# A change to a kernel

A Trainium2 kernel in raw Bass. Each change is traced through the code before it is run; then its result is given, and at the end why.

## The inputs

From the reference program:

~~~python
D_MODEL = 1024
BATCH = 1
SEQ = 512
DEPTH = 1
D_PLE = 256
HEAD_DIM = 64
ROPE_DIM = HEAD_DIM // 4
ROPE_THETA = 500000.0
N_HEADS_A = 8
N_HEADS_B = 8
WIDTH_A = N_HEADS_A * HEAD_DIM
WIDTH_B = N_HEADS_B * HEAD_DIM
N_IDX_HEADS = 8
IDX_DIM = 64
TOPK_MAX = 256
Q_BLOCK = 128
EPS = 1e-6
NEG = -1e30
SPLITS = (WIDTH_A, HEAD_DIM, HEAD_DIM, WIDTH_A,
          N_IDX_HEADS * IDX_DIM, IDX_DIM, N_IDX_HEADS,
          WIDTH_B, WIDTH_B, WIDTH_B, N_HEADS_B, WIDTH_B)
D_IN = sum(SPLITS)
ROPE_THETA_2 = 10000.0
BLOCK = 128
SWA_HEADS = 8
SWA_KV_HEADS = 2
SWA_GROUP = SWA_HEADS // SWA_KV_HEADS
WINDOW = 128
MLA_HEADS = 8
MLA_NOPE_DIM = 64
MLA_ROPE_DIM = 32
MLA_V_DIM = 64
MLA_QK_DIM = MLA_NOPE_DIM + MLA_ROPE_DIM
Q_LORA_RANK = 384
KV_LORA_RANK = 256
D_FF = -(-8 * D_MODEL // (3 * 256)) * 256
IN_WIDTH = int(sum(IN_SIZES))
IN_OFFSETS = [int(v) for v in np.cumsum(IN_SIZES)[:-1]]
_drawn_inputs = setup_inputs
def setup_inputs(seed=0):
    out = dict(first_inputs(seed))
    for name, value in second_inputs(seed + 1).items():
        if name != "x":
            out[name + "_2"] = value
    return out
def setup_inputs(seed=0):
    import zlib
    import numpy as np
    out = dict(_drawn_inputs(seed))
    spreads = {}
    factors = {'g_post': 4.427,
     'g_ple': 4.707,
     'mix_norm_g_2': 8.0,
     'swa_sinks_2': 182.463,
     'q_norm_g_2': 8.0,
     'kv_norm_g_2': 8.0,
     'ffn_norm_g_2': 5.708,
     'final_norm_g_2': 23.931}
    for name, (base, spread) in spreads.items():
        noise = np.random.default_rng([zlib.crc32(name.encode()), seed]).standard_normal(out[name].shape)
        drawn = base * np.exp(spread * noise) if base else spread * noise
        out[name] = __import__('jax').numpy.asarray(drawn.astype(out[name].dtype))
    for name, factor in factors.items():
        out[name] = (out[name] * factor).astype(out[name].dtype)
    return out
~~~

## The kernel

This version passes the check below. Parts that the changes do not touch are left out, as marked.

~~~python
from contextlib import ExitStack
import numpy as np
import concourse.bass as bass
from concourse import mybir
F32 = mybir.dt.float32
F32R = mybir.dt.float32r
BF16 = mybir.dt.bfloat16
ALU = mybir.AluOpType
ACT = mybir.ActivationFunctionType
P = 128
S = 512
NB = S // P
D = 1024
KD = D // P
DH = 64
H = 8
# ... lines 17 to 62 left out
    for n, half, freqs in (
        ("1", 8, f(500000.0) ** (-np.arange(8, dtype=f) / f(8))),
        ("2", 32, f(10000.0) ** (-np.arange(0, 64, 2, dtype=f) / f(64))),
        ("3", 16, f(10000.0) ** (-np.arange(0, 32, 2, dtype=f) / f(32))),
    ):
# ... lines 68 to 71 left out
def halves_apart():
    head, half, f = np.meshgrid(np.arange(H), np.arange(2), np.arange(DH // 2), indexing="ij")
    at = S // 2 * (head // 4) + P * half + DH // 2 * (head % 4) + f
# ... lines 75 to 82 left out
def plan_weights():
# ... lines 84 to 103 left out
    unit("ga", D, 4, [(w1, O_GA, WA)])
    unit("qa", D, 4, [(w1, O_QA, WA)])
    unit("gb", D, 4, [(w1, O_GB, WA)])
# ... lines 107 to 116 left out
    unit("sq", D, 4, [("w_swa_q", 0, 512)])
    unit("skv", D, 8, [(w2, O2_KV, 256)])
# ... lines 119 to 125 left out
    unit("ukv", KVR, 2, [("w_ukv_2", DH, DH)], H)
# ... lines 127 to 132 left out
        unit(f"wp{i}", D, 4, [("w_out_2", 512 * i, 512)])
    for i in range(DFF // 256):
        unit(f"f{i}", D, 4, [("w_gate_2", 256 * i, 256), ("w_up_2", 256 * i, 256)])
# ... lines 136 to 142 stand in the diff
        self.name, self.index = name, index
        self.units = [(h, b) for h in range(H) for b in range(NB)]
        self.keys = keys
# ... lines 146 to 152 left out
ATT = {n: Attn(n, i, k) for i, (n, k) in enumerate((("fox", causal_keys), ("dsa", causal_keys),
                                                    ("swa", band_keys), ("mla", causal_keys)))}
NU = NB * H
SIDE = {"fox": ("ga", "qa"), "dsa": ("m0", "m1"), "swa": ("n0", "n1"), "mla": ("n2", "n3")}
# ... lines 157 to 231 left out
def build(nc, dram, out):
    ctx = ExitStack()
    with ctx:
        def sb(name, shape, dt=F32):
            return ctx.enter_context(nc.sbuf_tensor(name, shape, dt))
        def sem(name):
            return ctx.enter_context(nc.semaphore(name))
        def place(name, offset, shape, dt=F32):
            with ExitStack() as st:
                if offset:
                    st.enter_context(nc.sbuf_tensor("below_" + name, [P, int(offset * 256)], F32))
                return st.enter_context(nc.sbuf_tensor(name, shape, dt))
# ... lines 244 to 267 left out
        sq = sb("sq", [P, 2, S])
# ... lines 269 to 296 left out
        sgM = [place(f"sgM{i}", at, [P, NB, S]) for i, at in enumerate((123, 0, 8, 92))]
# ... lines 298 to 303 left out
        yA, yB = place("yA", 72, [P, KD, S]), place("yB", 88, [P, KD, S])
        zH, zL = place("zH", 115, [P, NB, S], F32R), [place(f"zL{i}", at, [P, 2, S], F32R) for i, at in enumerate((16, 36))]
        z_hi1 = [t[:, j, :] for t in (zH, uH) for j in range(NB)]
# ... lines 307 to 313 stand in the diff
        kd2 = place("kd2", 60, [P, 2, 2, NB, P], F32R)
        skS = place("skS", 68, [P, 2, 2, S], F32R)
        vsS = place("vsS", 76, [P, 2, NB, 2, DH], F32R)
# ... lines 317 to 332 left out
        gates2 = ([sgN0[:, j, :] for j in range(NB)] + [sgN1[:, j, :] for j in range(NB)]
                  + [sq[:, 0, :], sq[:, 1, :], ssum[:], sgN2[:]] + [sgN3[:, j, :] for j in range(NB)])
# ... lines 335 to 352 left out
        w_landed = [sem(f"w_landed{i}") for i in range(2)]
        w_hi_ready, w_lo_ready, w_used = sem("w_hi_ready"), sem("w_lo_ready"), sem("w_used")
# ... lines 355 to 362 left out
        roped = sem("roped")
# ... lines 364 to 372 left out
        split_hi, split_lo, v_lo_ready = sem("split_hi"), sem("split_lo"), sem("v_lo_ready")
# ... lines 374 to 380 left out
        x_new, y_ready = sem("x_new"), sem("y_ready")
# ... lines 382 to 386 left out
        fin_bias, fin_inv = sem("fin_bias"), sem("fin_inv")
        half_scaled = [sem(f"half_scaled{i}") for i in range(2)]
        dve_step, act_step = sem("dve_step"), sem("act_step")
# ... lines 390 to 396 stand in the diff
            return ((tQ, tK), (oddQ, oddK))[j % 2][part][:, :].bitcast(F32R)
        def pair_lo(part, j):
            return (qbT, kbT)[part][:, j, :].bitcast(F32R)
# ... lines 400 to 412 left out
        def wait_used(eng, c):
            if c in LAST_OF:
                wait_filled(eng, LAST_OF[c], len(USE[LAST_OF[c]]) - 1)
            else:
                eng.wait_ge(w_used, sum(1 for i in range(c + 1) if i not in LAST_OF))
# ... lines 418 to 424 left out
        def p_views(a, i, pt, part):
            h, b = a.units[i]
            at = [p_place(a, h, kb, b) for kb in p_order(a, h, b)]
            step = at[1] - at[0] if len(at) > 1 else 1
            return pt[:, part, at[0]:at[-1] + 1:step, :]
        def t_view(a, i):
# ... lines 431 to 436 stand in the diff
            steps_ready, chunks_ready = ((qi_hi, w_hi_ready), (qi_lo, w_lo_ready))[part_]
            if k % 4 == 3:
                eng.wait_ge(chunks_ready, k // 4 + 1)
            else:
                eng.wait_ge(steps_ready, 3 * (k // 4) + k % 4 + 1)
        def qi_done(ins, part_, k):
            steps_ready, chunks_ready = ((qi_hi, w_hi_ready), (qi_lo, w_lo_ready))[part_]
# ... lines 444 to 449 left out
        landed, total = [], [0, 0]
        for c, (per, _, ps, _) in enumerate(CHUNKS):
            total[c % 2] += sum(16 * (per if heads > 1 else 1) for _, _, _, _, _, heads in ps) if c >= 2 else 0
            landed.append(total[c % 2])
        block = ctx.enter_context(nc.Block())
        @block.sync
        def _(sp_):
            sp_.dma_start(gv[:], dram["gains"]).then_inc(gains_landed, 16)
            xv = dram["xT"].rearrange("(k p) t -> p k t", p=P)
            def load(c):
                if c >= 2:
                    sp_.wait_ge(w_hi_ready, c - 1)
                    sp_.wait_ge(w_lo_ready, c - 1)
                per, n, ps, _ = CHUNKS[c]
                v = w_view(w_raw, c)
                for arr, r0, c0, w, off, heads in ps:
                    if heads > 1:
                        for k in range(per):
                            rows = dram[arr][0, r0 + k * P:r0 + (k + 1) * P, :].rearrange("p (h d) -> p h d", h=heads)
                            sp_.dma_start(v[:, k, :].rearrange("p (h d) -> p h d", h=heads),
                                          rows[:, :, c0:c0 + w]).then_inc(w_landed[c % 2], 16)
                        continue
                    src = dram[arr][0, r0:r0 + per * P, c0:c0 + w].rearrange("(k p) n -> p k n", p=P)
                    sp_.dma_start(v[:, :, off:off + w], src).then_inc(w_landed[c % 2], 16)
            def load_cum(h):
                sp_.dma_start(cB[:, h % 2, :], cum_dram[h:h + 1, :].broadcast_to([P, S])).then_inc(cum_landed[h % 2], 16)
            def stack_head(h):
                sp_.wait_ge(pair_hi_ready, 2 * (h // 2) + 2)
                sp_.wait_ge(pair_lo_ready, 2 * (h // 2) + 2)
                r = slice(DH * (h % 2), DH * (h % 2) + DH)
                hi, lo = ([f(p, h // 2)[r, :] for p in range(2)] for f in (pair_hi, pair_lo))
                for dst, top, bottom in ((fQ[:, h % 2, :], hi[0], lo[0]), (fK[:, h % 2, 0, :], hi[1], hi[1]),
                                         (fK[:, h % 2, 1, :], lo[1], lo[1])):
                    sp_.dma_start(dst[0:DH].bitcast(F32), top.bitcast(F32)).then_inc(head_landed[h % 2], 16)
                    sp_.dma_start(dst[DH:P].bitcast(F32), bottom.bitcast(F32)).then_inc(head_landed[h % 2], 16)
            arr, _, c0, w, _, _ = CHUNKS[0][2][0]
            for i in range(len(X_PIECES)):
                a, b = X_PIECES[i]
                sp_.dma_start(xT[:, a:b, :], xv[:, a:b, :]).then_inc(x_landed[i], 16)
                a, b = W_PIECES[i]
                src = dram[arr][0, a * P:b * P, c0:c0 + w].rearrange("(k p) n -> p k n", p=P)
                dst = w_raw[:, a // 4, 512 * (a % 4):512 * (a % 4) + 512 * (b - a)]
# ... lines 492 to 509 stand in the diff
                    sp_.dma_start(cst[:], dram["cst"][:, P:]).then_inc(cst_landed, 16)
                if c == UNITS["vb"][0]:
                    wait_emptied(sp_, "cum", 0)
                    sp_.dma_start(cum_dram, cT[:, :]).then_inc(cum_stored, 16)
                    sp_.wait_ge(cum_stored, 16)
                    for h in range(2):
                        load_cum(h)
                if c == UNITS["ga"][0] + 1:
                    for h in range(2):
                        stack_head(h)
                if c == UNITS["qa"][0]:
                    for h in range(2, H):
                        wait_emptied(sp_, "fox.l", NB * (h - 1) - 1)
                        load_cum(h)
                        stack_head(h)
                if c == UNITS["wo0"][0] + 1:
                    sp_.wait_ge(u_lo_ready, 16)
                    sp_.dma_start(xT[:], xv).then_inc(x_back, 16)
                if c == UNITS["ya0"][0]:
                    sp_.wait_ge(u_lo_ready, 8)
                    sp_.dma_start(pr[:], dram["pT"].rearrange("(k p) t -> p k t", p=P)).then_inc(p_landed, 16)
                if c == UNITS["skv"][0]:
                    sp_.wait_ge(x_new, 16)
                    sp_.dma_start(x_dram, xT[:].rearrange("p k t -> p (k t)")).then_inc(x_stored, 16)
                    wait_filled(sp_, "wo1", NB - 1)
                    sp_.dma_start(rot[:].rearrange("p c t -> p (c t)"), dram["rot"]).then_inc(rot_landed, 16)
                if c == UNITS["za0"][0]:
                    wait_emptied(sp_, "mla.o", H - 1)
                    sp_.dma_start(xT[:].rearrange("p k t -> p (k t)"), x_dram).then_inc(x_back, 16)
                if c == UNITS["down"][0] + 4:
                    sp_.wait_ge(ff_lo, NF)
                    sp_.dma_start(gfin[:], dram["final_norm_g_2"].broadcast_to([P, D])).then_inc(small_landed, 16)
            for b in range(NB):
                for half in (1, 0):
                    at = slice(S * half, S * half + S)
                    sp_.wait_ge(half_scaled[half], b + 1)
                    sp_.dma_start(out[0, b * P:(b + 1) * P, at], xr[:, b, at]).then_inc(stored, 16)
            sp_.wait_ge(stored, 32 * NB)
        @block.gpsimd
        def _(pool):
# ... lines 550 to 552 left out
            def lo_through(c_end):
                for c in range(next_chunk[0], min(c_end + 1, len(CHUNKS))):
                    n = CHUNKS[c][0] * CHUNKS[c][1]
                    if c == UNITS["pg0"][0] + 1:
                        pool.wait_ge(x_new, 5)
# ... lines 558 to 568 stand in the diff
                        continue
                    pool.wait_ge(w_hi_ready, c + 1)
                    pool.tensor_tensor(out=w_lo[:, c % 2, 0:n], in0=w_raw[:, c % 2, 0:n],
                                       in1=w_hi[:, c % 2, 0:n].bitcast(F32), op=ALU.subtract).then_inc(w_lo_ready, 1)
# ... lines 573 to 579 left out
            def lo_quarter(c, q):
                n = CHUNKS[c][0] * CHUNKS[c][1] // 4
                at = slice(q * n, q * n + n)
                if q == 0:
                    pool.wait_ge(w_hi_ready, c + 1)
                ins = pool.tensor_tensor(out=w_lo[:, c % 2, at], in0=w_raw[:, c % 2, at],
                                         in1=w_hi[:, c % 2, at].bitcast(F32), op=ALU.subtract)
# ... lines 587 to 589 left out
            def scale_rows(name, sc_):
                a = ATT[name]
                for i in range(NU):
# ... lines 593 to 599 left out
                    for n, at in enumerate(SIDE_LO[name]):
                        if i in at:
                            lo_quarter(UNITS[SIDE[name][1]][0] + n, at.index(i))
# ... lines 603 to 605 left out
            def split_pair(j):
                for p, t in enumerate((qbT, kbT)):
                    pool.wait_ge(pair_hi_ready, 2 * j + p + 1)
                    pool.tensor_tensor(out=pair_lo(p, j), in0=t[:, j, :], in1=pair_hi(p, j).bitcast(F32),
                                       op=ALU.subtract).then_inc(pair_lo_ready, 1)
            def split_head(h, parts=(0, 1)):
                for p in parts:
                    t, m_, n = ((mqT, mQ, MQK), (mkT, mK, DH))[p]
                    pool.wait_ge(mla_hi_ready, 2 * h + p + 1)
                    pool.tensor_tensor(out=m_[0:n, h % 2, 1, :], in0=t[0:n, h, :],
                                       in1=m_[0:n, h % 2, 0, :].bitcast(F32), op=ALU.subtract).then_inc(mla_lo_ready, 1)
# ... lines 617 to 635 left out
        def _(act):
            nxt = [2]
            def hi_through(c_end):
                for c in range(nxt[0], min(c_end + 1, len(CHUNKS))):
                    n = CHUNKS[c][0] * CHUNKS[c][1]
                    act.wait_ge(w_landed[c % 2], landed[c])
                    if c >= 2:
                        wait_used(act, c - 2)
                    act.activation(w_hi[:, c % 2, 0:n], w_raw[:, c % 2, 0:n], ACT.Copy).then_inc(w_hi_ready, 1)
                    nxt[0] = c + 1
# ... lines 646 to 652 left out
            def square(n, j, src):
                if summed(n, j) >= 2:
                    act.wait_ge(sum_ready, summed(n, j - 1))
                act.activation(sq[:, j % 2, :], src, ACT.Square).then_inc(sq_ready, 1)
            def rms(n):
                wait_filled(act, f"norm{n}", 0)
                empties(act.activation(rT[:], bank_of(f"norm{n}", 0)[:, 0:NB], ACT.Sqrt, scale=1.0 / D, bias=EPS),
                        f"norm{n}", 0)
            def hi_half(c, q):
                n = CHUNKS[c][0] * CHUNKS[c][1] // 2
                at = slice(q * n, q * n + n)
                if q == 0:
                    act.wait_ge(w_landed[c % 2], landed[c])
                    wait_used(act, c - 2)
                ins = act.activation(w_hi[:, c % 2, at], w_raw[:, c % 2, at], ACT.Copy)
                if q == 1:
                    ins.then_inc(w_hi_ready, 1)
                    nxt[0] = c + 1
                elif c in BY_DVE:
                    ins.then_inc(first_half_hi, 1)
            def silu(g, j):
                wait_emptied(act, ("ga", "gb")[g], j)
# ... lines 675 to 680 left out
            def split_head(h):
                if h >= 2:
                    wait_filled(act, "mla.l", NB * (h - 1) - 1)
                for t, m_, n in ((mqT, mQ, MQK), (mkT, mK, DH)):
                    act.activation(m_[0:n, h % 2, 0, :], t[0:n, h, :], ACT.Copy).then_inc(mla_hi_ready, 1)
            def exps(name, sc_, pt, rows):
                a = ATT[name]
                scale = MQK ** -0.5 if name == "mla" else DH ** -0.5
                for i in range(NU + LAG_PV + 1):
                    if i > LAG_PV and (i - LAG_PV) % NB == 0:
# ... lines 691 to 694 left out
                        act.activation(rows[:, :], bank_of(name + ".o", h)[DH:P, :], ACT.Copy).then_inc(rows_moved, 1)
                    if LAG_HI <= i < NU + LAG_HI:
# ... lines 697 to 700 left out
                        act.activation(p_views(a, u, pt, 0), t_view(a, u), ACT.Copy).then_inc(p_hi, 1)
# ... lines 702 to 722 left out
            def split_high(tm_, st, n_roped):
                act.wait_ge(roped, n_roped)
                for b in range(NB):
                    act.activation(st[:, b, :, 0:DH], tm_[:, b, :].rearrange("p (h d) -> p h d", h=H),
                                   ACT.Copy).then_inc(split_hi, 1)
            def once_high(dst, src):
                act.activation(dst, src, ACT.Copy).then_inc(split_hi, 1)
            def twice_high(dst, src):
                for c in range(2):
                    act.activation(dst[:, :, c * DH:(c + 1) * DH], src, ACT.Copy).then_inc(split_hi, 1)
# ... lines 733 to 735 left out
            for j in range(KD + 1):
                if j < KD:
                    act.wait_ge(x_landed[piece_of(X_PIECES, j)], 16)
                    act.activation(aH[:, j, :], xT[:, j, :], ACT.Copy, scale=gv[:, GV["pre"] + j:GV["pre"] + j + 1]).then_inc(a_hi_ready, 1)
# ... lines 740 to 757 left out
            act.activation(cum_table[:], tab("cum")[:, 3 * P:], ACT.Copy).then_inc(cum_rounded, 1)
# ... lines 759 to 781 left out
            for b in range(NB):
                wait_filled(act, "vb", b)
                act.activation(vbS[:, b, :, 0, :], bank_of("vb", b)[:].rearrange("p (h d) -> p h d", h=H), ACT.Copy,
                               scale=rT[:, b:b + 1]).then_inc(split_hi, 1)
# ... lines 786 to 798 left out
            for i in range(8):
                act.wait_ge(u_mul, i + 1)
                act.activation(uH[:, i, :], tmp[:, i % 2, :], ACT.Copy).then_inc(u_hi_ready, 1)
# ... lines 802 to 813 left out
            def sums_high(base, y, z_hi, next_y, next_w):
                for t in range(KD):
# ... lines 816 to 820 left out
                    act.activation(z_hi[t], y[:, t, :], ACT.Copy).then_inc(u_hi_ready, 1)
            sums_high(0, yA, z_hi1, "yb1", "wo0")
            for j in range(2):
                act.wait_ge(p_landed, 16)
                act.activation(pH[:, j, :], pr[:, j, :], ACT.Copy).then_inc(p_hi_ready, 1)
# ... lines 826 to 832 left out
            hi_half(UNITS["pg0"][0], 0)
            rms(2)
            hi_half(UNITS["pg0"][0], 1)
            for j in range(NB):
                evac("e", j, eT[:, j, :])
            for j in range(KD):
                act.wait_ge(x_new, j + 1)
                act.activation(aH[:, j, :], xT[:, j, :], ACT.Copy).then_inc(a_hi_ready, 1)
# ... lines 841 to 843 left out
                if j == 2:
                    hi_through(UNITS["pg0"][0] + 1)
            for n in range(2):
                ahead(f"pg{n}")
                for j in range(NB):
                    t = 4 * n + j
                    if t >= 2:
                        act.wait_ge(y_ready, t - 1)
# ... lines 852 to 854 left out
                    if t >= 1:
                        act.wait_ge(y_ready, t)
                        square(3, t - 1, oT[:, t - 1, :])
            halves = (slice(0, S // 2), slice(S // 2, S))
# ... lines 859 to 862 left out
            act.wait_ge(last_y, 1)
            act.activation(sq[:, 1, halves[0]], oT[:, 7, halves[0]], ACT.Square).then_inc(last_square, 1)
            act.wait_ge(y_ready, 8)
# ... lines 866 to 878 stand in the diff
                evac("sq", j, tm2[:, j, :])
            act.wait_ge(rt_ready, 4)
            ahead("skv")
            for b in range(NB):
                evac("skv", b, skv[:, b, :], src=bank_of("skv", b)[:, 0:256], scale=rT[:, b:b + 1])
            hi_through(UNITS["skv"][0] + UNITS["skv"][1] + 1)
# ... lines 885 to 900 stand in the diff
                        act.wait_ge(ql_sq, 4 * n + b - 1)
                    act.activation(sq[:, b % 2, 0:w], t[:, b, 0:w], ACT.Square,
                                   accum_out=qs[:, n, b:b + 1]).then_inc(ql_sq, 1)
                act.wait_ge(ql_sq, 4 * n + 4)
                act.activation(qs[:, n, 4:8], qs[:, n, 0:4], ACT.Sqrt, scale=1.0 / w, bias=EPS).then_inc(ql_r, 1)
            hi_through(UNITS["n0"][0] + 1)
            for stage, tiles, dst, g, base in (("t.cq", 3, cqH, "q", 0), ("t.ck", 2, ckH, "kv", 3)):
                for j in range(tiles):
                    wait_filled(act, stage, j)
                    act.activation(dst[:, j, :], bank_of(stage, j)[:], ACT.Copy,
# ... lines 911 to 913 left out
            def heads_out(u, j, t):
                wait_filled(act, u, j)
                act.activation(t[0:DH, 2 * j, :], bank_of(u, j)[0:DH, :], ACT.Copy)
                empties(act.activation(t[0:DH, 2 * j + 1, :], bank_of(u, j)[DH:P, :], ACT.Copy), u, j)
            def values_high(b):
                wait_filled(act, "ukv", b)
                act.activation(mvS[:, b, :, 0, :], bank_of("ukv", b)[:].rearrange("p (h d) -> p h d", h=H),
                               ACT.Copy).then_inc(split_hi, 1)
# ... lines 922 to 927 left out
            for q in range(2):
                hi_half(UNITS["ukv"][0], q)
            for j in range(NB):
                if j == NB - 1:
                    hi_through(UNITS["n2"][0])
# ... lines 933 to 938 left out
            hi_through(UNITS["n2"][0] + 1)
# ... lines 940 to 946 left out
            for i in range(8):
                o = (oA, oB)[i // 4]
                act.wait_ge(*att_done("swa" if i < 4 else "mla"))
                act.activation(uH2[:, i, :], o[:, i % 4, :], ACT.Copy).then_inc(u_hi_ready, 1)
# ... lines 951 to 956 left out
            for j in range(KD):
# ... lines 958 to 960 left out
                act.activation(aH[:, j, :], xT[:, j, :], ACT.Copy, scale=gv[:, GV["ffn"] + j:GV["ffn"] + j + 1]).then_inc(a_hi_ready, 1)
# ... lines 962 to 964 left out
            for f in range(DFF // 256):
# ... lines 966 to 969 left out
                for j in range(2):
                    t = 2 * f + j
                    act.wait_ge(ff_prod, t + 1)
                    act.activation(fH[:, t, :], fg[:, j, :], ACT.Copy).then_inc(ff_hi, 1)
            hi_through(len(CHUNKS) - 1)
            for b in range(NB):
# ... lines 976 to 986 left out
                act.activation(xr[:, b, 0:S], xr[:, b, 0:S], ACT.Copy, scale=qs[:, 1, 4 + b:5 + b]).then_inc(half_scaled[0], 1)
        @block.vector
        def _(dve):
# ... lines 990 to 994 left out
            def once_low(dst, hi, src):
                splits[0] += 1
                dve.wait_ge(split_hi, splits[0])
                dve.tensor_tensor(out=dst, in0=src, in1=hi.bitcast(F32), op=ALU.subtract).then_inc(split_lo, 1)
            def mult(o, a, b):
                return dve.tensor_tensor(out=o, in0=a, in1=b, op=ALU.mult)
            def add_sq(n, j):
                dve.wait_ge(sq_ready, 8 * (n - 1) + j + 1)
                if j == 0:
                    if n > 1:
                        wait_filled(dve, f"norm{n - 1}", 0)
                    dve.tensor_copy(ssum[:], sq[:, 0, :]).then_inc(sum_ready, 1)
                else:
                    dve.wait_ge(sum_ready, summed(n, j))
                    dve.tensor_tensor(out=ssum[:], in0=ssum[:], in1=sq[:, j % 2, :], op=ALU.add).then_inc(sum_ready, 1)
            def rms(n, meanwhile=None):
                wait_emptied(dve, f"norm{n}", 0)
                dve.reciprocal(rT[:], rT[:]).then_inc(rt_ready, 1)
                dve.wait_ge(rt_ready, n)
                for b in range(NB):
                    ins = dve.tensor_scalar(rB[:, b * P:(b + 1) * P], ident[:], rT[:, b:b + 1], None, ALU.mult)
                ins.then_inc(diag_ready, 1)
                if meanwhile:
                    meanwhile()
                wait_filled(dve, f"norm{n}", 1)
                if n == 3:
                    return
                empties(dve.tensor_copy(rB[:], bank_of(f"norm{n}", 1)[:]), f"norm{n}", 1)
                wait_emptied(dve, f"norm{n}", 1)
# ... lines 1024 to 1106 left out
            splits = [0]
            def low_half(c, q):
                n = CHUNKS[c][0] * CHUNKS[c][1] // 2
                at = slice(q * n, q * n + n)
                if q == 0:
                    dve.wait_ge(w_lo_ready, c)
                    dve.wait_ge(first_half_hi, BY_DVE.index(c) + 1)
                else:
                    dve.wait_ge(w_hi_ready, c + 1)
                ins = dve.tensor_tensor(out=w_lo[:, c % 2, at], in0=w_raw[:, c % 2, at],
                                        in1=w_hi[:, c % 2, at].bitcast(F32), op=ALU.subtract)
                if q == 1:
                    ins.then_inc(w_lo_ready, 1)
            def split_low(tm_, st):
                for b in range(NB):
                    splits[0] += 1
                    dve.wait_ge(split_hi, splits[0])
                    dve.tensor_tensor(out=st[:, b, :, DH:P], in0=tm_[:, b, :].rearrange("p (h d) -> p h d", h=H),
                                      in1=st[:, b, :, 0:DH].bitcast(F32), op=ALU.subtract).then_inc(split_lo, 1)
            def twice_low(dst, hi, src):
                splits[0] += 2
                dve.wait_ge(split_hi, splits[0])
                for c in range(2):
                    dve.tensor_tensor(out=dst[:, :, c * DH:(c + 1) * DH], in0=src,
                                      in1=hi[:, :, c * DH:(c + 1) * DH].bitcast(F32), op=ALU.subtract).then_inc(split_lo, 1)
            def blend(base, names, y, part, z_hi, z_lo, gates):
                def low(t):
                    dve.wait_ge(u_hi_ready, 2 * base + 8 + t + 1)
                    dve.tensor_tensor(out=z_lo[t], in0=y[:, t, :], in1=z_hi[t].bitcast(F32),
                                      op=ALU.subtract).then_inc(u_lo_ready, 1)
# ... lines 1137 to 1155 left out
            for j in range(KD + 1):
                if j < KD:
                    dve.wait_ge(a_hi_ready, j + 1)
                    dve.scalar_tensor_tensor(out=aL[:, j, :], in0=xT[:, j, :], scalar=gv[:, GV["pre"] + j:GV["pre"] + j + 1],
                                             in1=aH[:, j, :].bitcast(F32), op0=ALU.mult, op1=ALU.subtract).then_inc(a_lo_ready, 1)
# ... lines 1161 to 1197 left out
            dve.tensor_tensor(out=lf_parts[:, 1, :], in0=lf[:, 3, :], in1=lf_parts[:, 0, :].bitcast(F32),
                              op=ALU.subtract).then_inc(logf_ready, 1)
# ... lines 1200 to 1231 left out
            for b in range(NB):
# ... lines 1233 to 1235 left out
                dve.wait_ge(split_hi, splits[0])
# ... lines 1237 to 1256 left out
                gate_tile("gb", j, gB[:, j, :])
# ... lines 1258 to 1262 left out
            for i in range(9):
# ... lines 1264 to 1271 left out
                if i >= 1:
                    dve.wait_ge(u_hi_ready, i)
                    dve.tensor_tensor(out=uL[:, i - 1, :], in0=tmp[:, (i - 1) % 2, :],
                                      in1=uH[:, i - 1, :].bitcast(F32), op=ALU.subtract).then_inc(u_lo_ready, 1)
# ... lines 1276 to 1278 left out
            for j in range(2):
                dve.wait_ge(p_hi_ready, j + 1)
                dve.tensor_tensor(out=pL[:, j, :], in0=pr[:, j, :], in1=pH[:, j, :].bitcast(F32),
                                  op=ALU.subtract).then_inc(p_lo_ready, 1)
# ... lines 1283 to 1300 left out
            def low_x(n, j, gnext):
                dve.wait_ge(a_hi_ready, 8 * n + j + 1)
                g = 1.0 if gnext is None else gv[:, GV[gnext] + j:GV[gnext] + j + 1]
                dve.scalar_tensor_tensor(out=aL[:, j, :], in0=xT[:, j, :], scalar=g, in1=aH[:, j, :].bitcast(F32),
                                         op0=ALU.mult, op1=ALU.subtract).then_inc(a_lo_ready, 1)
            for j in range(8):
                add_sq(2, j)
            low_half(UNITS["pg0"][0], 0)
            rms(2, lambda: low_half(UNITS["pg0"][0], 1))
            dve.wait_ge(x_back, 16)
            residual(1, "post", None, None)
            for t in range(9):
                if t < 8:
                    wait_emptied(dve, "e", t)
                if t == 7:
                    add_sq(3, 6)
                    for half in range(2):
                        at = slice(half * S // 2, (half + 1) * S // 2)
# ... lines 1319 to 1322 left out
                        mult(oT[:, 7, at], sg[:, 1, at], eT[:, 7, at]).then_inc((last_y, y_ready)[half], 1)
                elif t < 7:
                    wait_emptied(dve, f"pg{t // 4}", t % 4)
                    mult(oT[:, t, :], sg[:, t % 2, :], eT[:, t, :]).then_inc(y_ready, 1)
                    if t >= 1:
                        add_sq(3, t - 1)
# ... lines 1329 to 1335 stand in the diff
            link(mult(rot[:, 0, :], rot[:, 0, :], rB[:]))
            link(mult(rot[:, 1, :], rot[:, 1, :], rB[:]))
            for j in (0, 2):
                for x in (j, j + 1):
                    wait_emptied(dve, "sq", x)
                rope_halves(tm2[:, j, :], tm2[:, j + 1, :], rot[:, 0, :], rot[:, 1, :], rpq[:, 0, :], rpq[:, 1, :])
# ... lines 1342 to 1353 stand in the diff
                dve.wait_ge(ql_r, n + 1)
                link(dve.reciprocal(qs[:, n, 4:8], qs[:, n, 4:8]))
                for b in range(NB):
# ... lines 1357 to 1359 left out
            for stage, tiles, hi, lo, g, base in (("t.cq", 3, cqH, cqL, "q", 0), ("t.ck", 2, ckH, ckL, "kv", 3)):
                for j in range(tiles):
                    dve.wait_ge(c_hi_ready, base + j + 1)
                    empties(dve.scalar_tensor_tensor(
                        out=lo[:, j, :], in0=bank_of(stage, j)[:], scalar=gv[:, GV[g] + j:GV[g] + j + 1],
                        in1=hi[:, j, :].bitcast(F32), op0=ALU.mult, op1=ALU.subtract), stage, j)
# ... lines 1366 to 1376 left out
            for q in range(2):
                low_half(UNITS["ukv"][0], q)
# ... lines 1379 to 1381 left out
            for i in range(2):
                dve.tensor_tensor(out=mK[DH:MQK, i, 1, :], in0=krS[DH:MQK, :], in1=mK[DH:MQK, i, 0, :].bitcast(F32),
                                  op=ALU.subtract).then_inc(kr_split, 1)
# ... lines 1385 to 1391 left out
            for b in range(NB):
                splits[0] += 1
                dve.wait_ge(split_hi, splits[0])
                empties(dve.tensor_tensor(out=mvS[:, b, :, 1, :], in0=bank_of("ukv", b)[:].rearrange("p (h d) -> p h d", h=H),
                                          in1=mvS[:, b, :, 0, :].bitcast(F32), op=ALU.subtract), "ukv", b)
# ... lines 1397 to 1402 left out
            for i in range(8):
# ... lines 1404 to 1407 left out
                dve.tensor_tensor(out=uL2[:, i, :], in0=o[:, i % 4, :], in1=uH2[:, i, :].bitcast(F32),
                                  op=ALU.subtract).then_inc(u_lo_ready, 1)
# ... lines 1410 to 1420 left out
            for f in range(DFF // 256):
# ... lines 1422 to 1432 left out
                for j in range(2):
                    t = 2 * f + j
                    dve.wait_ge(ff_hi, t + 1)
                    dve.tensor_tensor(out=fL[:, t, :], in0=fg[:, j, :], in1=fH[:, t, :].bitcast(F32),
                                      op=ALU.subtract).then_inc(ff_lo, 1)
# ... lines 1438 to 1450 left out
        def _(pe):
# ... lines 1452 to 1472 left out
            def part(unit, c, j, in_hi, in_lo, token_major, in_ready, k_first, k0, k1, turn=(ROUNDED, REST)):
                first, n_chunks, total, n = UNITS[unit]
                if k0 == 0 and j == 0 and ROUNDED in turn:
                    pe.wait_ge(w_hi_ready, c + 1)
# ... lines 1477 to 1523 left out
            def spread(n, busy=0):
                o = open_bank(f"norm{n}", 1)
                keep_busy(o, busy)
                pe.wait_ge(diag_ready, n)
                fills(pe.matmul(o[:], ones[:], rB[:], start=True, stop=True), f"norm{n}", 1)
# ... lines 1529 to 1538 left out
            def attention(name, scores, values, sc_, pt, v_stage=None):
                a = ATT[name]
                for i in range(NU + LAG_PV + 1):
# ... lines 1542 to 1567 left out
                    if i >= LAG_PV + NB - 1 and (i - LAG_PV + 1) % NB < 2:
# ... lines 1569 to 1576 left out
                        for kb in ((0, 3), (1, 2))[half]:
                            q0, q1 = a.queries(kb)
                            cols = slice(q0 * P, q1 * P)
                            at = p_place(a, h, kb, q0)
# ... lines 1581 to 1636 left out
            pe.wait_ge(split_lo, NB)
            for j in range(NB):
                for t in range(3 * j, min(3 * j + 3, H)):
                    turn_tile("t.qi", t, lambda b: spI[:, b, t, :].bitcast(F32))
                if j >= 2:
                    if j == 2:
                        pe.wait_ge(split_lo, NB + 2)
# ... lines 1644 to 1663 left out
            pe.wait_ge(split_lo, NB + 4)
# ... lines 1665 to 1669 left out
            for jb in range(NB):
                later = cum_table[:, 0:S - jb * P]
                for part_ in range(2):
                    ins = pe.matmul(o[0:H, jb * P:S], lf_parts[:, part_, jb * H:(jb + 1) * H], later,
                                    start=(jb == 0 and part_ == 0), stop=(jb == NB - 1 and part_ == 1), skip_group_check=True)
# ... lines 1675 to 1681 left out
            first = UNITS["gb"][0]
            for k in range(CHUNKS[first][0]):
                for j in range(NB):
                    part("gb", first, j, aH, aL, False, None, 0, k, k + 1)
            for j in range(H):
                if j == 0:
                    pe.wait_ge(split_lo, 2 * NB + 5)
                turn_tile("t.qa", j, lambda b: spA[:, b, j, :].bitcast(F32))
                if j % 2:
                    part("gb", first + 1, j // 2, aH, aL, False, None, 0, 0, CHUNKS[first + 1][0])
# ... lines 1692 to 1698 left out
            for n, u in enumerate(("ya0", "yb0", "ya1", "yb1")):
# ... lines 1700 to 1709 left out
            spread(2)
            for j in range(NB, KD):
                part("e", e_chunk, j, pH, pL, False, None, 0, 0, 2)
# ... lines 1713 to 1726 stand in the diff
            pe.wait_ge(ql_scaled, 4)
            for j in range(3):
                turn_tile("t.cq", j, lambda b: ql[:, b, j * P:(j + 1) * P])
            pe.wait_ge(ql_scaled, 8)
# ... lines 1731 to 1737 stand in the diff
                      lambda h, kb: vsS[:, h // 4, kb, :, :], sc2, pT2)
            pe.wait_ge(roped, 7 + NB)
            turn_tile("t.kr", 0, lambda b: kvl[:, b, KVR:KVR + MR], rows=MR)
# ... lines 1741 to 1745 left out
            first = UNITS["ukv"][0]
            for j in range(NB):
                part("ukv", first, j, ckH, ckL, True, None, 0, 0, CHUNKS[first][0])
# ... lines 1749 to 1755 left out
            attention("mla", mla_scores,
                      lambda h, kb: mvS[:, kb, h, :, :], sc2, pT2, "ukv")
            for n, u in enumerate(("za0", "zb0", "za1", "zb1")):
# ... lines 1759 to 1766 left out
            for j in range(NB):
                part("f0", first + 1, j, aH, aL, False, a_ready(3), 0, 0, CHUNKS[first + 1][0])
                if j == 1:
                    spread(5)
# ... lines 1771 to 1779 left out
            for c in range(first, first + n_chunks):
                pe.wait_ge(w_hi_ready, c + 1)
# ... lines 1782 to 1820 left out
~~~

## The check

Each version is built for the chip and then run in the instruction-level simulator with its race detector on. The run must end, and the outputs must be finite and agree with the reference within bounds. A version can fail by a data race, a semaphore race, a deadlock, NaN or inf, wrong values, a read of memory that it has not written, or a refusal by the build. The simulator fills memory that was never written with NaN and refuses most reads of bytes that still belong to an earlier tile.

## Change 1, to the kernel above

~~~diff
--- before.py
+++ after.py
@@ -136,7 +136,7 @@
     unit("down", DFF, 2, [("w_down_2", 0, D)])
     return chunks, units
 CHUNKS, UNITS = plan_weights()
-BY_DVE = [UNITS["ga"][0] + 1, UNITS["gb"][0] + 1, UNITS["pg0"][0], UNITS["sq"][0] + 1, UNITS["ukv"][0]]
+BY_DVE = [UNITS["ga"][0] + 1, UNITS["gb"][0] + 1, UNITS["pg0"][0], UNITS["sq"][0] + 1, UNITS["skv"][0], UNITS["ukv"][0]]
 LAST_OF = {f + n - 1: name for name, (f, n, _, _) in UNITS.items()}
 class Attn:
     def __init__(self, name, index, keys):
@@ -307,7 +307,7 @@
         z_lo1 = [zL[j // 2][:, j % 2, :] for j in range(NB)] + [uL[:, j, :] for j in range(NB)]
         pT2 = place("pT2", 0, [P, 2, PT_W, P], F32R)
         tm2 = place("tm2", 16, [P, NB, S])
-        qH, qL = place("qH", 24, [P, NB, S], F32R), place("qL", 32, [P, NB, S], F32R)
+        qH = place("qH", 24, [P, NB, S], F32R)
         rot = place("rot", 40, [P, 2, S])
         sqS = place("sqS", 40, [P, H, S], F32R)
         skv = place("skv", 56, [P, NB, 256])
@@ -390,7 +390,7 @@
         first_half_hi = sem("first_half_hi")
         last_gate, last_y, last_square = sem("last_gate"), sem("last_y"), sem("last_square")
         rows_moved = sem("rows_moved")
-        rot_landed, sq_stacked = sem("rot_landed"), sem("sq_stacked")
+        rot_landed, q_hi_moved, q_lo_moved = sem("rot_landed"), sem("q_hi_moved"), sem("q_lo_moved")
         x_dram = nc.dram_tensor("x_scratch", (P, KD * S), F32, kind="Internal").ap()
         cum_dram = nc.dram_tensor("cum_scratch", (H, S), F32, kind="Internal").ap()
         def pair_hi(part, j):
@@ -431,6 +431,8 @@
             h, b = a.units[i]
             n = (a.keys(b)[1] - a.keys(b)[0]) * P
             return bank_of(a.name + ".t", i)[:, 0:n].rearrange("p (k q) -> p k q", q=P)
+        def rows_of(h, half):
+            return slice(DH // 2 * (h % 4), DH // 2 * (h % 4 + 1)), 2 * (h // 4) + half
         def qi_step(buf, k):
             return buf[:, k // 4, 512 * (k % 4):512 * (k % 4) + 512]
         def qi_ready(eng, part_, k):
@@ -492,18 +494,7 @@
                 sp_.dma_start(dst.rearrange("p (k n) -> p k n", n=w), src).then_inc(qi_landed[i], 16)
             sp_.dma_start(bfg[:], dram["b_forget"].broadcast_to([P, H])).then_inc(small_landed, 16)
             sp_.dma_start(snk[:, 0, :], dram["swa_sinks_2"].broadcast_to([P, H])).then_inc(small_landed, 16)
-            def stack_queries():
-                sp_.wait_ge(split_lo, 3 * NB + 5)
-                q = DH // 2
-                for h in range(H):
-                    r = slice(q * (h % 4), q * (h % 4) + q)
-                    for n, part_ in enumerate((qH, qL)):
-                        for half in range(2):
-                            at = slice(DH * n + q * half, DH * n + q * half + q)
-                            sp_.dma_start(sqS[at, h, :].bitcast(F32), part_[r, 2 * (h // 4) + half, :].bitcast(F32)).then_inc(sq_stacked, 16)
             for c in range(2, len(CHUNKS)):
-                if c == UNITS["n0"][0] + 1:
-                    stack_queries()
                 load(c)
                 if c == UNITS["sm"][0]:
                     sp_.dma_start(ident[:], dram["cst"][:, 0:P]).then_inc(cst_landed, 16)
@@ -558,11 +549,12 @@
                     if c == UNITS["sq"][0] + 1:
                         pool.wait_ge(w_landed[c % 2], landed[c])
                         wait_used(pool, c - 2)
-                        pool.wait_ge(w_hi_ready, c)
                         for q in range(2):
-                            at = slice(q * n // 2, (q + 1) * n // 2)
+                            at = slice(q * n // 4, (q + 1) * n // 4)
+                            if q == 1:
+                                pool.wait_ge(y_ready, 8)
                             ins = pool.tensor_copy(w_hi[:, c % 2, at], w_raw[:, c % 2, at])
-                            ins.then_inc((first_half_hi, w_hi_ready)[q], 1)
+                        ins.then_inc(first_half_hi, 1)
                     if c in BY_DVE:
                         pool.wait_ge(w_lo_ready, c + 1)
                         next_chunk[0] = c + 1
@@ -866,13 +858,15 @@
             act.activation(sq[:, 1, halves[1]], oT[:, 7, halves[1]], ACT.Square).then_inc(sq_ready, 1)
             act.activation(qs[:, 0, 0:1], ones[:, 0:1], ACT.Sqrt)
             rms(3)
-            nxt[0] = UNITS["sq"][0] + 2
+            act.wait_ge(w_landed[(UNITS["sq"][0] + 1) % 2], landed[UNITS["sq"][0] + 1])
+            wait_used(act, UNITS["sq"][0] - 1)
+            hi_half(UNITS["sq"][0] + 1, 1)
             for j in range(KD):
                 act.wait_ge(x_new, 8 + j + 1)
                 act.activation(aH[:, j, :], xT[:, j, :], ACT.Copy, scale=gv[:, GV["mix"] + j:GV["mix"] + j + 1]).then_inc(a_hi_ready, 1)
                 square(4, j, xT[:, j, :])
-            act.wait_ge(w_hi_ready, UNITS["sq"][0] + 2)
-            hi_through(UNITS["skv"][0])
+            for q in range(2):
+                hi_half(UNITS["skv"][0], q)
             rms(4)
             ahead("sq")
             for j in range(NB):
@@ -885,16 +879,28 @@
             act.wait_ge(roped, 6)
             for j in range(NB):
                 once_high(qH[:, j, :], tm2[:, j, :])
+            moves = [(h, half) for h in range(H) for half in range(2)]
+            def move_high(at, to):
+                act.wait_ge(split_hi, 3 * NB + 5)
+                for h, half in moves[at:to]:
+                    r, t = rows_of(h, half)
+                    act.activation(sqS[DH // 2 * half:DH // 2 * (half + 1), h, :], qH[r, t, :].bitcast(F32), ACT.Copy).then_inc(q_hi_moved, 1)
+            move_high(0, 8)
             act.wait_ge(roped, 6 + NB)
             for kv in range(2):
                 twice_high(kd2[:, kv, 0], skv[:, :, kv * DH:(kv + 1) * DH])
             for kv in range(2):
                 once_high(vsS[:, kv, :, 0, :], skv[:, :, (2 + kv) * DH:(3 + kv) * DH])
             for n, (u, t, w) in enumerate((("ql", ql, QR), ("kvl", kvl, KVR))):
+                if n == 1:
+                    hi_through(UNITS[u][0] + 1)
+                    move_high(12, 16)
                 ahead(u)
                 full = CHUNKS[UNITS[u][0]][1]
                 for b in range(NB):
                     evac(u, b, t[:, b, :], src=bank_of(u, b)[:, 0:full], scale=rT[:, b:b + 1])
+                    if n == 0 and b in (1, 2):
+                        move_high(6 + 2 * b, 8 + 2 * b)
                 for b in range(NB):
                     wait_emptied(act, u, b)
                     if 4 * n + b >= 2:
@@ -1329,7 +1335,8 @@
             low_half(UNITS["sq"][0] + 1, 0)
             rms(3, lambda: low_half(UNITS["sq"][0] + 1, 1))
             residual(2, "ple", 4, "mix")
-            rms(4)
+            low_half(UNITS["skv"][0], 0)
+            rms(4, lambda: low_half(UNITS["skv"][0], 1))
             dve.wait_ge(small_landed, 32)
             link(dve.tensor_scalar(snk[:, 1, :], snk[:, 0, :], -1.0, None, ALU.mult))
             dve.wait_ge(rot_landed, 16)
@@ -1342,12 +1349,18 @@
             for b in range(NB):
                 wait_emptied(dve, "skv", b)
                 rope_block(skv[:, b, 0:2 * DH].rearrange("p (h d) -> p h d", h=2), b, 2, 32, "2", rp2)
-            for j in range(NB):
-                once_low(qL[:, j, :], qH[:, j, :], tm2[:, j, :])
+            splits[0] += NB
+            rotated_split = splits[0]
             for kv in range(2):
                 twice_low(kd2[:, kv, 1], kd2[:, kv, 0], skv[:, :, kv * DH:(kv + 1) * DH])
             for kv in range(2):
                 once_low(vsS[:, kv, :, 1, :], vsS[:, kv, :, 0, :], skv[:, :, (2 + kv) * DH:(3 + kv) * DH])
+            dve.wait_ge(split_hi, rotated_split)
+            for h in range(H):
+                for half in range(2):
+                    r, t = rows_of(h, half)
+                    dve.tensor_tensor(out=sqS[DH + DH // 2 * half:DH + DH // 2 * (half + 1), h, :], in0=tm2[r, t, :],
+                                      in1=qH[r, t, :].bitcast(F32), op=ALU.subtract).then_inc(q_lo_moved, 1)
             for j in range(4):
                 evac("t.sk", j, skS[:, j // 2, j % 2, :])
             for n, (t, w) in enumerate(((ql, QR), (kvl, KVR))):
@@ -1713,14 +1726,14 @@
             gemm("pg0", aH, aL, False, a_ready(1), by_rows=True)
             gemm("pg1", aH, aL, False)
             norm(3, 1)
-            spread(3, 1)
+            spread(3, 2)
             keep_busy(open_bank("sq", 0), 2)
             gemm("sq", aH, aL, False, a_ready(2), lambda: norm(4), by_rows=True)
             spread(4)
             gemm("skv", aH, aL, True)
             gemm("ql", aH, aL, True)
             gemm("kvl", aH, aL, True)
-            pe.wait_ge(split_lo, 3 * NB + 9)
+            pe.wait_ge(split_lo, 2 * NB + 9)
             for j in range(4):
                 turn_tile("t.sk", j, lambda b: kd2[:, j // 2, j % 2, b, :].bitcast(F32))
             side("swa", 0, 8)
@@ -1731,7 +1744,8 @@
             for j in range(2):
                 turn_tile("t.ck", j, lambda b: kvl[:, b, j * P:(j + 1) * P])
             side("swa", 8, SIDE_FIRST["swa"])
-            pe.wait_ge(sq_stacked, 64 * H)
+            pe.wait_ge(q_hi_moved, 2 * H)
+            pe.wait_ge(q_lo_moved, 2 * H)
             for j in range(4):
                 wait_emptied(pe, "t.sk", j)
             attention("swa", stacked(lambda h: sqS[:, h, :], lambda h, m: skS[:, h // 4, m, :]),
~~~

### Trace

1. The diff, hunk by hunk.
 - `BY_DVE` gains `UNITS["skv"][0]` as entry 4, so ukv becomes entry 5.
 - `qL` goes; `sq_stacked` becomes `q_hi_moved` and `q_lo_moved`.
 - `rows_of` is added; SP's `stack_queries` is removed.
 - Pool copies only two quarters of w_hi for chunk sq+1, with a wait on `y_ready` 8 and one `first_half_hi` increment.
 - ACT does the second half of sq+1 and both halves of skv, and adds `move_high` (qH to sqS).
 - DVE takes low_half of skv, drops qL and writes the low rows of sqS itself.
 - PE: `spread(3, 2)`, split_lo threshold 21 to 17, two waits in place of `sq_stacked`.

2. Chunk sq+1, coverage. It holds n = 4*512 = 2048 columns. Pool writes [0,512) and [512,1024); ACT's `hi_half(..., 1)` writes [1024,2048). The whole is covered. ACT waits `landed[sq+1]` and `wait_used(act, sq-1)`, which is c-2. `hi_half` sets nxt to sq+2, as the removed assignment did.

3. Does `w_hi_ready` sq+2 still cover Pool's half for PE? Not by itself, since ACT increments it without waiting on Pool. But DVE's `low_half(sq+1, 0)` waits `first_half_hi` 4 before `residual(2, ...)`, which raises x_new 9 and up. ACT's aH waits those, and `gemm("sq", ..., a_ready(2), ...)` waits aH. Pool's writes are therefore ordered before PE by that chain. The load of sq+3 waits `w_lo_ready` sq+2, which follows DVE's reads.

4. `first_half_hi` counts. ACT gives 1, 2, 3 for ga+1, gb+1 and pg0; Pool gives 4; skv gives 5; ukv gives 6. Could 5 arrive before 4? ACT reaches `hi_half(skv, 0)` only after x_new 16, which DVE raises after its wait for 4. No mix-up there.

5. Does Pool's `wait_ge(y_ready, 8)` close a cycle? The t loop gives seven increments, and half 1 of t = 7 gives the eighth. Pool has already waited for the use of sq-1. The printed producers of y_ready need nothing that Pool issues later. No cycle shows.

6. skv on DVE. `low_half(skv, 0)` waits `w_lo_ready` >= skv, which DVE itself raised for sq+1, and `first_half_hi` 5, which ACT raises before `rms(4)`. ACT's wait for use of chunk sq stood before `rms(4)` in the old code too. Pool then waits `w_lo_ready` skv+1 before ql. w_lo of the reused slot is free, because ACT's `wait_used` precedes increment 5. This holds.

7. Move coverage and addresses. `move_high` takes (0,8), then (8,10) at b = 1, (10,12) at b = 2 and (12,16) at n = 1: 16 moves, which PE's 2*H asks for. DVE makes 16 as well. h = 0 reads rows 0:32 of tile 0; h = 7, half 1 reads rows 96:128 of tile 3. High goes to partitions 0:64, low to 64:128. DVE's two inputs share a start partition, so the quadrant hazard the Trainium skill gives for VectorE does not arise.

8. sqS sits at 40..56 KiB and rot at 40..44. Could the earlier moves overwrite rot while DVE reads it? ACT waits `roped` 6 before qH, after both `rope_halves` calls of the printed loop, so rot appears dead. Whether rp2 or another tile lies in 44..56 is in lines left out.

9. What orders `move_high`'s read of qH after ACT's own write? `once_high(qH[:, j, :], ...)` increments split_hi, and the guard is `act.wait_ge(split_hi, 3 * NB + 5)`, that is 17. Is 17 the count after the four qH writes? The old SP waited split_lo 3*NB+5 for qL's four, so split_lo stood at 13 before qL. The new PE threshold 2*NB+9 = 13 + 4 for kd2 agrees. So 17 is a right number for split_lo; the guard is on split_hi.

10. Are the two counts equal at that point? PE's waits give split_lo's make-up: NB for spI, then NB+2 and NB+4, then 2*NB+5 before spA is turned, so the last 5 must hold spA's four. No room is left for another four. ACT, however, also has `act.activation(vbS[:, b, :, 0, :], ...).then_inc(split_hi, 1)` for four b. The low side of vb is mostly left out, but a DVE loop over NB there shows `dve.wait_ge(split_hi, splits[0])`, and the printed twin for mvS advances splits and ends in `empties`, with no split_lo. Each printed low helper pairs one split_lo with one split_hi, so split_hi is 13 + 4 = 17 before qH and 21 after it.

11. The consequence. The guard for 17 is met before the first qH write. `move_high(0, 8)` follows directly: h = 0, half 0 reads qH tile 0, written four ACT instructions earlier; half 1 reads tile 1, written three earlier. No other wait stands between. Does queue order suffice on ACT? The Trainium skill says ScalarE's queue is strict FIFO, and its VectorE page measures stale same-engine reads without a semaphore, one case from a ScalarE accumulator. This kernel itself waits on ACT for ACT's writes: `wait_emptied(act, u, b)` before Square, and `act.wait_ge(ql_sq, 4 * n + 4)` before Sqrt. So the read is unordered in the detector's terms.

12. DVE's counterpart does not share this. `splits[0] += NB; rotated_split = splits[0]` gives 21, and the kd2 and vsS waits (25, 27) have passed by then. The later moves, (8,10) onwards, come after `wait_ge(roped, 6 + NB)` and evacuations; a left-out chain may order them. (0,8) has no such step.

13. Remaining places. `spread(3, 2)` only lengthens keep_busy. `hi_through(UNITS["kvl"][0] + 1)` comes after ql's evacuations, so its slot wait can be met. PE's `2 * NB + 9` matches kd2.

14. Weighing. The pipelining of weights closes. The fault met first is the stale threshold on split_hi: a count taken from split_lo that omits vbS's four, leaving qH's write and the moves' read unordered on ACT on every schedule. The doubt is the left-out vb low lines and hidden placements. The forecast is a data race on qH.

Verdict before the run: it fails with a data race (chance of passing: 27 in 100).

### Result

The version failed with a data race.

~~~text
RaceCondition: Single-core race (core 0)
READ(qH) without proper synchronization with prior op WRITE(qH) which is Activation instruction #413, but this READ is only synchronized with Activation instructions through #406.
Prior Instruction I-1950 : ACT Activation wait:S[roped]>=6 out=[dt.float32r@qH_set:[[2048, 128], [1, 512]]] in=[dt.float32@tm2_set:[[2048, 128], [1, 512]], 0, 1, 0] func=ActivationFunctionType.Copy  update:S[split_hi]++1
Current Instruction I-1955 : ACT Activation wait:S[split_hi]>=17 out=[dt.float32r@sqS_set:[[4096, 32], [1, 512]]] in=[dt.float32@qH_set:[[2048, 32], [1, 512]], 0, 1, 0] func=ActivationFunctionType.Copy  update:S[q_hi_moved]++1
~~~

## Trying a fix

Steps 9 to 11 found this: I-1955 waits `split_hi` >= 17, which leaves it ordered only through Activation #406, whereas I-1950, qH's write, is #413. A repair must count qH's four writes too: 4 * NB + 5 = 21, DVE's `rotated_split`.

~~~diff
--- before.py
+++ after.py
@@ -882,5 +882,5 @@
             moves = [(h, half) for h in range(H) for half in range(2)]
             def move_high(at, to):
-                act.wait_ge(split_hi, 3 * NB + 5)
+                act.wait_ge(split_hi, 4 * NB + 5)
                 for h, half in moves[at:to]:
                     r, t = rows_of(h, half)
~~~

At 21 the wait counts all four `once_high` writes of qH, and the later kd2 increments are issued behind it. Too high a count would stall ACT, because nothing before kd2 would fill it; the count of 21 rests on vbS's low side likely raising no `split_lo`. A second fault could lie in the early writes to sqS over tiles whose placement is left out. The message agrees with the count, so a pass is likelier than not. Chance of passing: 77 in 100.

The patched version passed the check.

The run confirms that with 21 the race is gone, no wait deadlocks and the outputs agree; the patched version was not run on a chip. The patch cures the fault: the moves now follow the completion of qH's four writes. It keeps every part of the change. The try says that a repair must count all four writes. That is stricter than the first call needs: its eight moves (h = 0 to 3) read only tiles 0 and 1, so by step 10's count a wait for 19 would order them. The one threshold in `move_high` also serves the calls for h = 4 to 7, which read tiles 2 and 3, and 21 covers all of them. That the later calls of `move_high` needed this wait is not shown.

## Why change 1 failed

The rule comes from the message: a read needs synchronization with the earlier write, even when both are on one engine. `3 * NB + 5` had been right on `split_lo`, after qL's four writes. On `split_hi` that count is already reached before qH's first write, so the wait for 17 counts none of qH's writes. Before the change SP read qH only after that count, which DVE raised after it had itself waited on `split_hi` for each qH tile.

Whether a chip would return stale data is unsettled. The Trainium skill (VectorE page) measures stale same-engine reads between consecutive instructions, including one case of a ScalarE accumulator output, but here other ACT instructions stand between write and read.

The trace in hindsight. Steps 9 to 11 decided it, and the run bears out their count of `split_hi`.

Step 11 has one false number: "half 1 reads tile 1, written three earlier". The order is four writes, then the half 0 move, then the half 1 move, so tile 1 was written four ACT instructions earlier, the same distance as tile 0.

Step 10 rested partly on left-out lines for the low side of `vbS`; the passing value of 21 fits its count. Step 8's doubt about tiles placed in 44 to 56 KiB, and step 12's left-out chain for the later moves, produce no failure in the patched version.

When a consumer moves to another engine and its wait is switched from one counter to another, recount the threshold from every increment of the new counter, and keep a completion wait or an explicit drain even where writer and reader share the ScalarE queue, unless something else already orders the read after the write.
